# A change to a kernel

A Trainium2 kernel in raw Bass. Each change is traced through the code before it is run; then its result is given, and at the end why.

## The inputs

From the reference program:

~~~python
D_MODEL = 1024
BATCH = 1
SEQ = 256
DEPTH = 1
D_MIX = D_MODEL
D_A = D_MIX // 2
D_B = D_MIX - D_A
N_HEADS_A = 8
HEAD_DIM_A = D_A // N_HEADS_A
N_GROUPS_B = 8
GROUP_DIM_B = D_B // N_GROUPS_B
CHUNK = 128
CONV_WIDTH = 31
D_IN = 2 * D_A + 2 * D_B
D_FF = -(-8 * D_MODEL // (3 * 256)) * 256
N_MOD = 6
EPS = 1e-6
CHUNK_2 = 64
MIX_WIDTH = D_MODEL
POOL_WIDTH = MIX_WIDTH // 2
POOL_WINDOWS = (2, 4, 8, 16)
POOL_GROUP = POOL_WIDTH // len(POOL_WINDOWS)
ATTN_HEADS = 8
HEAD_DIM = (MIX_WIDTH - POOL_WIDTH) // ATTN_HEADS
ATTN_WIDTH = ATTN_HEADS * HEAD_DIM
IDX_HEADS = 8
IDX_DIM = 64
TOPK_MAX = 256
Q_BLOCK = 128
ROPE_THETA = 10000.0
MEM_TOKENS = 256
MEM_HEADS = 4
MEM_HEAD_DIM = 128
MEM_WIDTH = MEM_HEADS * MEM_HEAD_DIM
N_GROUPS = 4
EXPERTS_PER_GROUP = 8
EXPERT_FF = 256
TOP_K_EXPERTS = 2
OFF_POOL = 0
OFF_Q = OFF_POOL + POOL_WIDTH
OFF_K = OFF_Q + ATTN_WIDTH
OFF_V = OFF_K + ATTN_WIDTH
OFF_QI = OFF_V + ATTN_WIDTH
OFF_KI = OFF_QI + IDX_HEADS * IDX_DIM
def setup_inputs(seed=0):
    out = dict(first_inputs(seed))
    for name, value in second_inputs(seed + 1).items():
        if name != "x":
            out[name + "_2"] = value
    return out
def setup_inputs(seed=0):
    import zlib
    import numpy as np
    out = dict(_drawn_inputs(seed))
    spreads = {}
    factors = {'a_ln_g': 3.538,
     'a_ln_b': 6.143,
     'b_conv_b': 2.86,
     'b_gn_b': 3.435,
     'mix_norm_2': 3.475,
     'pool_scale_2': 3.772,
     'q_norm_2': 8.0,
     'k_norm_2': 8.0,
     'idx_k_norm_2': 3.271,
     'xattn_norm_2': 8.0,
     'mem_norm_2': 8.0,
     'xattn_q_norm_2': 8.0,
     'xattn_k_norm_2': 8.0,
     'ffn_norm_2': 3.016,
     'router_group_b_2': 3.31,
     'router_expert_b_2': 6.293}
    for name, (base, spread) in spreads.items():
        noise = np.random.default_rng([zlib.crc32(name.encode()), seed]).standard_normal(out[name].shape)
        drawn = base * np.exp(spread * noise) if base else spread * noise
        out[name] = __import__('jax').numpy.asarray(drawn.astype(out[name].dtype))
    for name, factor in factors.items():
        out[name] = (out[name] * factor).astype(out[name].dtype)
    return out
~~~

## The kernel

This version passes the check below. Parts that the changes do not touch are left out, as marked.

~~~python
from contextlib import ExitStack
import numpy as np
import concourse.bass as bass
from concourse import mybir
F32 = mybir.dt.float32
F32R = mybir.dt.float32r
ALU = mybir.AluOpType
ACT = mybir.ActivationFunctionType
AX = mybir.AxisListType
P = 128
NT = 2
D = 1024
EPS = 1e-6
# ... lines 14 to 22 left out
class Engine:
    def __init__(self, sem):
        self.sem, self.count, self.items = sem, 0, []
    def do(self, fn, *args, after=(), signal=True, **kw):
        if signal:
            self.count += 1
        if len(args) == 1 and isinstance(args[0], ByRound):
            args = args[0].args
        self.items.append((fn, args, kw, flat(after), signal))
        return (self.sem, self.count) if signal else None
    def dma(self, fn, dst, src, sem, after=()):
        self.items.append((fn, (dst, src), {}, flat(after), sem))
    def last(self):
        return (self.sem, self.count)
    def emit_round(self, eng, i, per_round):
        seen = {}
        for fn, args, kw, after, signal in self.items:
# ... lines 40 to 46 left out
            if signal is True:
# ... lines 48 to 50 left out
    def emit(self, eng):
        seen = {}
        for fn, args, kw, after, signal in self.items:
# ... lines 54 to 58 left out
            if signal is True:
# ... lines 60 to 62 left out
def flat(tokens):
    if tokens is None:
# ... lines 65 to 67 left out
    return [t for part in tokens for t in flat(part)]
# ... lines 69 to 71 left out
class Chunk:
    def __init__(self, view, token):
        self.view, self.ready, self.free = view, token, None
def bc(ap, axis, shape):
    return ap.unsqueeze(axis).to_broadcast(shape)
class Unit:
    def __init__(self, chunk, view, last):
        self.chunk, self.view, self.last = chunk, view, last
        self.hi = self.lo = self.ready = None
def build(nc, A, out):
    ctx = ExitStack()
    with ctx:
# ... lines 84 to 88 left out
        X = sb("X", [P, NT, D])
        XN = sb("XN", [P, NT, D])
        ident = sb("ident", [P, P])
        ones = sb("ones", [P, P])
        Z = sb("Z", [P, NT, NZ])
        SR = sb("SR", [P, 2, 8, 256])
        QT = sb("QT", [P, 4, 256])
        KT = sb("KT", [P, 4, 256])
        PT = sb("PT", [P, 8, 2, P])
        YT = sb("YT", [P, 8, 256])
# ... lines 99 to 103 left out
        st = sb("st", [P, 64])
# ... lines 105 to 115 left out
        CN = sb("CN", [P, 3, 512], F32, first)
        JK = sb("JK", [P, 512], F32, first)
        KI = XN[:, 1, 0:256]
        cr = sb("cr", [P, 8, 32], F32, first)
# ... lines 120 to 129 left out
        ps = [ctx.enter_context(nc.psum_tensor(f"ps{i}", [P, 512], F32)) for i in range(8)]
# ... lines 131 to 137 left out
        bank_free = [None] * 8
# ... lines 139 to 144 left out
        def load(*parts):
            s = slot_turn[0] % len(slots)
            slot_turn[0] += 1
            dmas = [(dst(slots[s]), src) for dst, src in parts]
            slot_count[s] += 16 * len(dmas)
            c = Chunk(slots[s], (slot_sem[s], slot_count[s]))
            stream.append((slot_last[s], dmas, slot_sem[s]))
            slot_last[s] = c
            return c
        def kn(k, n):
            return lambda s: s[:, 0:k * n].rearrange("p (k n) -> p k n", k=k)
        def rows8(w, c0, n, k0, nk):
            return (kn(nk, n), w.rearrange("(p k) n -> p k n", p=P)[:, k0:k0 + nk, c0:c0 + n])
        def rows128(w, c0, n, k0, nk):
            return (kn(nk, n), w.rearrange("(k p) n -> p k n", p=P)[:, k0:k0 + nk, c0:c0 + n])
        def half(w, n, kh, rows=rows8):
            return load(rows(w, 512 * n, 512, 4 * kh, 4))
        small = []
        def const(dst, src, s):
            small.append((dst, src, s))
        def few(s):
            for x in [x for x in small if x[2] is s]:
                small.remove(x)
                stream.append((None, [x[0:2]], s))
        def vop(fn, *args, after=(), chain=True, **kw):
            own = v.last() if chain and v.count else None
            return v.do(fn, *args, after=[own, after], **kw)
# ... lines 172 to 177 left out
        mm, tr = nc.tensor.matmul, nc.tensor.transpose
        act = nc.scalar.activation
        tt, ts, stt = nc.vector.tensor_tensor, nc.vector.tensor_scalar, nc.vector.scalar_tensor_tensor
        red, copy = nc.vector.tensor_reduce, nc.vector.tensor_copy
        s_x, s_c0, s_cb, s_cb2 = sem("s_x"), sem("s_c0"), sem("s_cb"), sem("s_cb2")
# ... lines 183 to 185 left out
        stream.append((None, [(X[:, :, :], A["x"].rearrange("o (t p) d -> p (o t) d", p=P))], s_x))
# ... lines 187 to 204 left out
        for i, n in enumerate(("q_norm_2", "k_norm_2", "idx_k_norm_2")):
# ... lines 206 to 213 left out
        t_cn = gop(nc.gpsimd.memset, CN[:, :, :], 0.0)
        for q in range(3):
            g.dma(nc.gpsimd.dma_start, CN[0:P:32, q, :],
                  A["ada_b"][0, 2048 * q:2048 * q + 2048].rearrange("(j n) -> j n", j=4), s_cb, after=t_cn)
        t_cb = (s_cb, 48)
# ... lines 219 to 221 left out
        t_one = gop(nc.gpsimd.memset, ones[:, :], 1.0)
# ... lines 223 to 225 left out
        def rstd(dst, src, n, after):
            vop(ts, dst, src, 1.0 / n, EPS, ALU.mult, ALU.add, after=after)
# ... lines 228 to 233 left out
        def row_scale():
            vop(tt, rs[:, :], ss[:, :, 0], ss[:, :, 1], ALU.add, after=a.last())
            ss_free[0] = v.last()
            return rstd(rs[:, :], rs[:, :], D, None)
        def scaled(ready):
            out_ = []
            for t in range(NT):
                if t:
                    out_.append(aop(act, XN[:, t, :], X[:, t, :], ACT.Copy, scale=rs[:, t:t + 1],
                                    after=[ready], chain=False))
                else:
                    out_.append(vop(ts, XN[:, t, :], X[:, t, :], rs[:, t:t + 1], None, ALU.mult, after=ready,
                                    chain=False))
            return out_
        def turn_in(src, ready, cols=lambda k: slice(k, D, 8), kks=range(4), banks=None):
            jobs = []
            for kk in kks:
# ... lines 251 to 257 left out
                jobs.append((kk, b, tok))
            return jobs
        cols128 = lambda k: slice(P * k, P * k + P)
        def turn_out(jobs, dst, scale, shift, after, engine="both"):
            done = {}
            for kk, b, tok in jobs:
                these = []
                for k in (2 * kk, 2 * kk + 1):
# ... lines 266 to 268 left out
                    if on_act:
                        if shift is None:
                            these.append(aop(act, dst[:, k, :], src, ACT.Copy, scale=scale[:, k:k + 1],
                                             after=w, chain=False))
                        else:
                            these.append(aop(act, dst[:, k, :], src, ACT.Identity, scale=scale[:, k:k + 1],
                                             bias=shift[:, k:k + 1], after=w, chain=False))
                    elif shift is None:
                        these.append(vop(ts, dst[:, k, :], src, scale[:, k:k + 1], None, ALU.mult,
                                         after=w, chain=False))
                    else:
                        these.append(vop(ts, dst[:, k, :], src, scale[:, k:k + 1], shift[:, k:k + 1],
# ... lines 281 to 284 left out
        op_free = [None]
        def split(src, done, kks=range(4)):
            ready = {}
            for kk in kks:
                ks = slice(2 * kk, 2 * kk + 2)
                t1 = aop(act, AH[:, ks, :], src[:, ks, :], ACT.Copy, after=[done[kk], op_free[0]], chain=False)
                t2 = vop(tt, AL[:, ks, :], src[:, ks, :], AH[:, ks, :].bitcast(F32), ALU.subtract,
                         after=[t1, op_free[0]], chain=False)
# ... lines 293 to 297 left out
        def cut(chunk, n):
            out_ = []
            for i in range(0, n, 1024):
                w = min(1024, n - i)
                out_.append(Unit(chunk, chunk.view[:, i:i + w], i + w >= n))
            units.extend(out_)
            return out_
        def ahead(unit, m=UNITS - 1):
            if unit is not None:
                n_used[0] = units.index(unit) + 1
            upto = n_used[0] - 1 + m
            while n_split[0] <= min(upto, len(units) - 1):
                u = units[n_split[0]]
                i = n_split[0] % UNITS
                w = u.view.shape[1]
                u.index = i
                u.hi, u.lo = HI[:, i, 0:w], LO[:, i, 0:w]
                t1 = aop(act, u.hi, u.view, ACT.Copy, after=[u.chunk.ready, unit_free[i]], chain=False)
                u.ready = vop(tt, u.lo, u.view, u.hi.bitcast(F32), ALU.subtract, after=[t1, unit_free[i]],
                              chain=False)
                if u.last:
                    u.chunk.free = u.ready
                n_split[0] += 1
        def exact(dst, lh, ll, rh, rl, start, stop, after, signal=False):
            pe.do(mm, dst, lh, rh, start=start, stop=False, signal=False, after=after)
            pe.do(mm, dst, lh, rl, start=False, stop=False, signal=False)
            return pe.do(mm, dst, ll, rh, start=False, stop=stop, signal=signal)
        def declare(w, ns, rows, nk=8, k0=0):
            out_ = []
            for n in ns:
                us = []
                for kh in range(nk // 4):
                    c = load(rows(w, 512 * n, 512, k0 + 4 * kh, 4))
                    us += cut(c, 2048)
                out_.append((n, us))
            return out_
        def project(strips, ready, evac, bias=None, background=None, k0=0, banks=None):
            for n, us in strips:
                bb = [take(banks), take(banks)]
                if bias is not None:
                    for t in range(NT):
                        pe.do(mm, ps[bb[t]][:, :], ones[0:1, :], bias.view[0:1, 512 * n:512 * n + 512], start=True,
                              stop=False, signal=False, after=[bias.ready, t_one, bank_free[bb[t]]])
                for i, u in enumerate(us):
                    ahead(u)
                    for t in range(NT):
                        for j in range(2):
                            k = 2 * i + j
                            last = i == len(us) - 1 and j == 1
                            x = slice(512 * j, 512 * j + 512)
                            tok = exact(ps[bb[t]][:, :], AH[:, k0 + k, P * t:P * t + P], AL[:, k0 + k, P * t:P * t + P],
                                        u.hi[:, x], u.lo[:, x], k == 0 and bias is None, last,
                                        [ready[k0 + k], u.ready, bank_free[bb[t]]], signal=last or (t == 1 and j == 1))
                        if i == len(us) - 1:
                            evac_tok = tok
                            if t == 0:
                                first_tok = tok
                    unit_free[u.index] = tok
                    if background is not None:
                        next(background, None)
                for t in range(NT):
                    bank_free[bb[t]] = evac(n, t, bb[t], (first_tok, evac_tok)[t])
            op_free[0] = tok
            return tok
# ... lines 362 to 383 stand in the diff
                r = 32 * (j0 + h)
                for k in range(8):
                    tok = pe.do(mm, ps[b][64 * h:64 * h + 64, k:k + 1], CN[r:r + 1, q, k:512:8],
                                ones[r:r + 1, 0:1], start=True, stop=True, signal=(k == 7),
                                after=[ready, t_one, bank_free[b]])
            t = aop(act, colv[:, dst, :], ps[b][:, 0:8], ACT.Copy, after=[tok, free], chain=False)
            bank_free[b] = t
            return t
        def spread(q, j0, ready, n):
            b = take()
            r = 32 * (j0 + n)
            tok = pe.do(mm, ps[b][:, :], ones[r:r + 1, :], CN[r:r + 1, q, :], start=True, stop=True,
                        after=[ready, t_one, bank_free[b]])
# ... lines 397 to 409 left out
            return a.last(), tok
        w_in = A["w_in"].rearrange("o k n -> (o k) n")
        w_kv = A["xattn_wkv_2"].rearrange("o k n -> (o k) n")
        w_out = A["w_out"].rearrange("o k n -> (o k) n")
        def part(strips, w, n, kh):
            if kh == 0:
                strips.append((n, []))
            strips[-1][1].extend(cut(half(w, n, kh), 2048))
# ... lines 418 to 450 stand in the diff
            for n in range(2):
                t_x2 = squares(t, n, cx)
        vop(tt, rs[:, :], ss[:, :, 0], ss[:, :, 1], ALU.add, after=t_x2)
# ... lines 454 to 460 stand in the diff
        for kk, b, tok in jobs:
            t1 = vop(copy, XT[:, 2 * kk:2 * kk + 2, :], ps[b][:, :].rearrange("p (k n) -> p k n", k=2), after=tok,
                     chain=False)
# ... lines 464 to 470 stand in the diff
        ahead(None, 2)
        done = {}
        for kk in range(4):
            done[kk] = [vop(ts, XT[:, k, :], XT[:, k, :], colv[:, 4, k:k + 1], colv[:, 0, k:k + 1], ALU.mult,
                            ALU.add, after=[t_m1, t_sh1, t_xt], chain=False) for k in (2 * kk, 2 * kk + 1)]
        t_op = split(XT, done)
        BC = XN[:, :, :].rearrange("p t (a n) -> p (t a) n", n=512)
        bcs = []
        for i, n in enumerate(("a_ln_g", "a_ln_b", "b_gn_g", "b_gn_b")):
            bcs.append((BC[:, i, :], A[n].to_broadcast([P, 512]), s_bc))
# ... lines 481 to 489 left out
        t_pad = gop(nc.gpsimd.memset, YC[:, :, 0:30], 0.0, after=[t_op[7], t_op[5], t_op[3], t_op[1]])
# ... lines 491 to 494 left out
        tok = pe.do(tr, ps[b][:, 128:136], YT[0:8, 4, 0:P], ident[0:8, 0:8])
# ... lines 496 to 499 left out
        bank_free[b] = [t_cw, t_bs]
        WT = flat2(KT[:, :, :]).rearrange("p (h s) -> p h s", h=8)
        t_wT = []
        for hh in range(2):
            b = take()
            for h in range(4):
                tok = pe.do(tr, ps[b][:, h * P:(h + 1) * P], wsv[:, 4 * hh + h, :], ident[:, :],
                            signal=(h == 3), after=[t_ws, bank_free[b]])
            t = aop(act, WT[:, 4 * hh:4 * hh + 4, :], ps[b][:, :].rearrange("p (h s) -> p h s", h=4), ACT.Copy,
# ... lines 509 to 514 stand in the diff
        def by_channel(strips, i):
            for n, us in strips:
                for q, u in enumerate(us):
                    ahead(u)
                    for ct in range(4):
                        for j in range(2):
                            k = 2 * q + j
                            x = slice(512 * j + P * ct, 512 * j + P * ct + P)
                            tok = exact(ps[bb[ct]][:, 256 * i:256 * i + 256], u.hi[:, x], u.lo[:, x], AH[:, k, :],
                                        AL[:, k, :], k == 0, k == 7, [t_op[k], u.ready, bank_free[bb[ct]]],
# ... lines 525 to 532 stand in the diff
            t1 = aop(act, SG[:, ct, :], ps[b][:, 256:512], ACT.Sigmoid, bias=bcol[:, 4 + ct:5 + ct],
                     after=[toks[1, ct], c2], chain=False)
            t2 = vop(stt, YC[:, ct, 30:286], ps[b][:, 0:256], bcol[:, ct:ct + 1], SG[:, ct, :],
# ... lines 536 to 541 stand in the diff
        def taps(lo, hi):
            for j in range(lo, hi):
                for ct in range(4):
                    src = YC[:, ct, j:j + 256]
                    if j == 0:
                        prev[ct] = vop(ts, CV[:, ct, :], src, cw[:, ct, 0:1], cw[:, ct, 31:32], ALU.mult, ALU.add,
                                       after=[t_y[ct], t_cw, c2, t_pad], chain=False)
                    else:
                        prev[ct] = vop(stt, CV[:, ct, :], src, cw[:, ct, j:j + 1], CV[:, ct, :], ALU.mult, ALU.add,
                                       after=prev[ct], chain=False)
        def tap_steps(n):
            for j in range(0, TAPS, n):
                taps(j, min(j + n, TAPS))
                yield
        t_u = {}
        def in_out(n, t, b, tok):
            t_u[n, t] = aop(act, (U, V)[n][:, t, :], ps[b][:, :], ACT.Gelu, after=[tok], chain=False)
            return t_u[n, t]
        def token_norm():
            for t in range(NT):
                vop(nc.vector.bn_stats, st[:, 8 + 6 * t:14 + 6 * t], V[:, t, :], after=t_u[1, t], chain=False)
            for t in range(NT):
                for n in range(2):
                    aop(act, JK[:, :], MX[:, t, 512 * n:512 * n + 512], ACT.Square,
                        accum_out=mst[:, 2 * t + n:2 * t + n + 1], after=[cm.ready])
            for t in range(NT):
                vop(nc.vector.bn_aggr, st[:, 20 + 2 * t:22 + 2 * t], st[:, 8 + 6 * t:14 + 6 * t], chain=(t == 0))
            vop(ts, st[:, 24:26], st[:, 21:24:2], 1.0, EPS, ALU.mult, ALU.add)
            yield
            vop(tt, mst[:, 4:6], m4[:, :, 0], m4[:, :, 1], ALU.add, after=a.last())
            vop(ts, mst[:, 4:6], mst[:, 4:6], 1.0 / D, EPS, ALU.mult, ALU.add)
            aop(act, st[:, 24:26], st[:, 24:26], ACT.Sqrt, after=v.last(), chain=False)
            t1 = aop(act, mst[:, 4:6], mst[:, 4:6], ACT.Sqrt, after=v.last(), chain=False)
            yield
            vop(nc.vector.reciprocal, st[:, 24:26], st[:, 24:26], after=t1)
            vop(nc.vector.reciprocal, mst[:, 4:6], mst[:, 4:6], chain=False)
            t1 = v.last()
            for t in range(NT):
                box["mx", t] = aop(act, MX[:, t, :], MX[:, t, :], ACT.Copy, scale=mst[:, 4 + t:5 + t], after=t1,
                                   chain=False)
                vop(ts, V[:, t, :], V[:, t, :], st[:, 20 + 2 * t:21 + 2 * t], st[:, 24 + t:25 + t],
                    ALU.subtract, ALU.mult, chain=(t == 0), after=t1)
                gop(nc.gpsimd.tensor_tensor, V[:, t, :], V[:, t, :], BC[:, 0, :], ALU.mult, after=[v.last(), t_bc])
                box["v", t] = gop(nc.gpsimd.tensor_tensor, V[:, t, :], V[:, t, :], BC[:, 1, :], ALU.add)
            yield
            jobs = turn_in(lambda t: MX[:, t, :], [box["mx", t] for t in range(NT)])
            cm.free = jobs[-1][2]
            box["mt"] = turn_out(jobs, HM, gcol[:, 4, :], None, c1, engine="act")
            yield
        def mixing():
            for t in range(NT):
                b = take()
                for h in range(8):
                    tok = pe.do(mm, ps[b][:, 64 * h:64 * h + 64], WT[:, h, :], V[:, t, 64 * h:64 * h + 64],
                                start=True, stop=True, signal=(h == 7), after=[box["v", t], t_wT, bank_free[b]])
                y3 = Y[:, t, 0:512].rearrange("p (h d) -> p h d", h=8)
                vop(tt, y3, ps[b][:, :].rearrange("p (h d) -> p h d", h=8), bc(bs[:, :], 2, [P, 8, 64]),
                    ALU.add, after=[tok, t_bs], chain=False)
                bank_free[b] = v.last()
                gop(nc.gpsimd.tensor_tensor, Y[:, t, 0:512], Y[:, t, 0:512], U[:, t, :], ALU.mult,
                    after=[v.last(), t_u[0, t]])
                yield
            for t in range(NT):
                aop(act, JK[:, :], Y[:, t, 0:512], ACT.Square, accum_out=st2[:, t:t + 1], after=g.last())
            yield
        def key_norm():
            vop(ts, mst[:, 8:16], mst[:, 8:16], 1.0 / P, EPS, ALU.mult, ALU.add, after=box["km"])
            t1 = aop(act, mst[:, 8:16], mst[:, 8:16], ACT.Sqrt, after=v.last(), chain=False)
            yield
            vop(nc.vector.reciprocal, mst[:, 8:16], mst[:, 8:16], after=t1)
            for t in range(NT):
                k3 = KS[:, t, :].rearrange("p (h d) -> p h d", h=4)
                vop(tt, k3, k3, bc(mst[:, 8 + 4 * t:12 + 4 * t], 2, [P, 4, P]), ALU.mult, chain=(t == 0))
            box["ks"] = v.last()
            yield
        sg_ = st[:, 32:48].rearrange("p (t c) -> p t c", t=2)
        sv_ = st[:, 48:64].rearrange("p (t c) -> p t c", t=2)
        yb4 = Y[:, :, 512:1024].rearrange("p t (c d) -> p t c d", c=8)
        tm4 = TM[:, :, :].rearrange("p t (c d) -> p t c d", c=8)
        def group_norm():
            bbs = []
            for t in range(NT):
                b = take()
                for ct in range(4):
                    tok = pe.do(tr, ps[b][:, ct * P:(ct + 1) * P], CV[:, ct, t * P:(t + 1) * P], ident[:, :],
                                signal=(ct == 3), after=[prev, bank_free[b]])
                bbs.append((b, tok))
                vop(red, sg_[:, t, :], ps[b][:, :].rearrange("p (c d) -> p c d", c=8), AX.X, ALU.add, after=tok)
            box["cv"] = tok
            vop(ts, st[:, 32:48], st[:, 32:48], 1.0 / 64, None, ALU.mult)
            for t in range(NT):
                b = bbs[t][0]
                vop(tt, yb4[:, t], ps[b][:, :].rearrange("p (c d) -> p c d", c=8), bc(sg_[:, t, :], 2, [P, 8, 64]),
                    ALU.subtract, chain=(t == 0))
                bank_free[b] = v.last()
                aop(act, TM[:, t, :], Y[:, t, 512:1024], ACT.Square, after=v.last(), chain=False)
            t1 = a.last()
            yield
            for t in range(NT):
                vop(red, sv_[:, t, :], tm4[:, t], AX.X, ALU.add, after=t1, chain=False)
            vop(ts, st[:, 48:64], st[:, 48:64], 1.0 / 64, EPS, ALU.mult, ALU.add)
            t1 = aop(act, st[:, 48:64], st[:, 48:64], ACT.Sqrt, after=v.last(), chain=False)
            yield
            vop(nc.vector.reciprocal, st[:, 48:64], st[:, 48:64], after=t1)
            for t in range(NT):
                vop(tt, yb4[:, t], yb4[:, t], bc(sv_[:, t, :], 2, [P, 8, 64]), ALU.mult, chain=(t == 0))
            for t in range(NT):
                vop(tt, Y[:, t, 512:1024], Y[:, t, 512:1024], BC[:, 2, :], ALU.mult, after=t_bc, chain=(t == 0))
            for t in range(NT):
                vop(tt, Y[:, t, 512:1024], Y[:, t, 512:1024], BC[:, 3, :], ALU.add, chain=(t == 0))
                aop(act, Y[:, t, 512:1024], Y[:, t, 512:1024], ACT.Silu, after=v.last(), chain=False)
            box["bc"] = v.last()
            yield
            for t in range(NT):
                aop(act, JK[:, :], Y[:, t, 512:1024], ACT.Square, accum_out=st2[:, 2 + t:3 + t])
            rstd(st2[:, 4:8], st2[:, 0:4], 512, a.last())
            for t in range(NT):
                for i in range(2):
# ... lines 660 to 690 stand in the diff
                    box["km"] = aop(act, JK[:, P * h:P * h + P], ps[b][:, P * h:P * h + P], ACT.Square,
                                    accum_out=mst[:, 8 + 4 * t + h:9 + 4 * t + h], after=[tok], chain=(h == 0))
# ... lines 693 to 715 stand in the diff
        jobs = turn_in(lambda t: Y[:, t, :], v.last())
        t_op = split(YT, turn_out(jobs, YT, gcol[:, 6, :], None, [c1, c2, t_ytfree]))
        GA = flat2(SR[:, 1, 0:4, :])
        GB = flat2(SR[:, 1, 4:8, :])
        def spread_into(dst, q, j0, ready, free):
            for n in range(2):
                b, tok = spread(q, j0, ready, n)
                d = dst[:, 512 * n:512 * n + 512]
                bank_free[b] = aop(act, d, ps[b][:, :], ACT.Copy, after=[tok, free], chain=False)
# ... lines 725 to 741 left out
        t_ga = spread_into(GA, 1, 0, t_q1, [prev, t_cvfree])
        t_gb = spread_into(GB, 2, 2, t_q2, [t_y])
        project(out_strips, t_op, gated(GA, [t_ga]))
        w_fi = A["w_ffn_in"].rearrange("o k n -> (o k) n")
        w_fo = A["w_ffn_out"].rearrange("o k n -> (o k) n")
        def ffn_units(i):
            cg = load(rows8(w_fi, 256 * i, 256, 0, 8))
            cu = load(rows8(w_fi, DFF + 256 * i, 256, 0, 8))
            co = load((kn(2, D), w_fo[256 * i:256 * i + 256, :].rearrange("(j p) n -> p j n", p=P)))
# ... lines 751 to 758 left out
        t_op = split(YT, turn_out(jobs, YT, colv[:, 4, :], colv[:, 2, :], [t_m2, t_sh2]))
# ... lines 760 to 775 left out
        for i in range(NPAIR + 1):
            if i < NPAIR:
                gu, co = ffn_gu[i], ffn_w[i][2]
                if i + 1 < NPAIR:
                    ffn_w.append(ffn_units(i + 1))
                    nxt = cut(ffn_w[i + 1][0], 2048)
                    outs_next = cut(co, 2048)
                    ffn_gu.append(nxt + cut(ffn_w[i + 1][1], 2048))
                else:
                    outs_next = cut(co, 2048)
                bb = [take(range(4)), take(range(4))]
            for z in range(4):
# ... lines 788 to 798 left out
                for j in range(2):
                    b = bb[j]
                    for kk in range(4):
                        k = 4 * q + kk
                        x = slice(256 * kk + P * j, 256 * kk + P * j + P)
                        tok = exact(ps[b][:, 256 * h:256 * h + 256], u.hi[:, x], u.lo[:, x], AH[:, k, :],
                                    AL[:, k, :], k == 0, k == 7, [t_op[k], u.ready, bank_free[b]],
                                    signal=(kk == 3))
                    if z == 3:
# ... lines 808 to 815 left out
                        pend.append((f, t4))
                unit_free[u.index] = tok
            outs = outs_next
        op_free[0] = tok
# ... lines 820 to 823 left out
        nfg = load((lambda s: s[:, 0:D], A["norm_f_g"].rearrange("(o d) -> o d", o=1).to_broadcast([P, D])))
        w2 = A["w_in_2"].rearrange("o k n -> (o k) n")
        s_qi = declare(w2, [4], rows128)
        ckw = load(rows128(w2, 2560, NZ - 2560, 0, 8))
        u_kw = cut(ckw, 8 * (NZ - 2560))
        s_q = declare(w2, [1], rows128)
        for n in range(2):
            b, tok = spread(0, 2, t_q3, n)
            bank_free[b] = vop(stt, GA[:, 512 * n:512 * n + 512], ps[b][:, :], 1.0,
                               nfg.view[:, 512 * n:512 * n + 512], ALU.add, ALU.mult, after=[tok, nfg.ready],
                               chain=(n == 0))
        nfg.free = v.last()
        t_gb = spread_into(GB, 0, 0, t_q3, v.last())
# ... lines 837 to 846 left out
        t_op = split(YT, turn_out(jobs, YT, gcol[:, 2, :], None, c3))
# ... lines 848 to 854 left out
        RT = CN[:, :, :].rearrange("p a n -> p (a n)")
        CG = RT[:, 0:384].rearrange("p (i t d) -> p i t d", i=3, t=2)
        SN = RT[:, 384:768].rearrange("p (i t d) -> p i t d", i=3, t=2)
# ... lines 858 to 869 left out
        def heads(c0, nh, n, cos, sin, norm):
# ... lines 871 to 873 left out
            hs = st[:, 0:2 * nh].rearrange("p (t h) -> p t h", t=2)
            tz = [t_z[n, t] for t in range(NT)]
            if norm:
# ... lines 877 to 880 left out
                vop(ts, st[:, 0:2 * nh], st[:, 0:2 * nh], 1.0 / 64, EPS, ALU.mult, ALU.add)
                t1 = aop(act, st[:, 0:2 * nh], st[:, 0:2 * nh], ACT.Sqrt, after=v.last(), chain=False)
                yield
# ... lines 884 to 890 left out
            yield
            for t in range(NT):
                vop(tt, zz[t], zz[t], tmp[t], ALU.add, chain=(t == 0))
            if norm:
                vop(nc.vector.reciprocal, st[:, 0:2 * nh], st[:, 0:2 * nh], after=t1)
                for t in range(NT):
                    vop(tt, zz[t], zz[t], bc(hs[:, t, :], 2, [P, nh, 64]), ALU.mult, chain=(t == 0))
            yield
        def mark(name, box):
            box[name] = v.last()
            yield
        project(s_qi, t_op, z_out)
# ... lines 903 to 905 left out
        for t in range(NT):
            b = take()
            for k in range(8):
                x = slice(W72 * k, W72 * k + W72)
                tok = exact(ps[b][:, 0:W72], AH[:, k, P * t:P * t + P], AL[:, k, P * t:P * t + P], u.hi[:, x],
                            u.lo[:, x], k == 0, k == 7, [t_op[k], u.ready, bank_free[b]], signal=(k == 7))
# ... lines 912 to 915 left out
        bg = chainof(heads(2048, 8, 4, rope[:, 0], rope[:, 1], False),
                     heads(2560, 1, 5, CG[:, 2], SN[:, 2], True), mark("qi", box))
        s_k = declare(w2, [2], rows128)
        project(s_q, t_op, z_out, background=bg)
        for _ in bg:
            pass
        for t in range(NT):
            vop(ts, st2[:, 8 + 8 * t:16 + 8 * t], Z[:, t, 2624:2632], float(64 ** -0.5 * 8 ** -0.5), None, ALU.mult,
                chain=False, after=t_z[5, t])
        t_wi = v.last()
        bg = chainof(heads(512, 8, 1, CG[:, 0], SN[:, 0], True), mark("q", box))
        s_v = declare(w2, [3], rows128)
        s_u = declare(w2, [0], rows128)
        project(s_k, t_op, z_out, background=bg)
# ... lines 930 to 940 left out
        QI = YT[:, 4:8, :]
        t_qiT = turn_heads(2048, QI, box["qi"])
        b = take()
        for r in range(2):
            for t in range(NT):
                tok = pe.do(tr, ps[b][0:64, 256 * r + P * t:256 * r + P * t + P], Z[:, t, 2560:2624],
                            ident[:, :], signal=(t == 1), after=[box["qi"], bank_free[b]])
        aop(act, KI[0:64, :], ps[b][0:64, 0:256], ACT.Copy, after=tok, chain=False)
        t_ki = aop(act, KI[64:128, :], ps[b][0:64, 256:512], ACT.Copy, after=tok, chain=False)
        bank_free[b] = t_ki
        SX = XN[:, 0, :].rearrange("p (a t n) -> p a t n", a=2, t=2)
        def pair_scores(t, W, lhs, rhs, ready, quad, banks=None):
            bb = [take(banks), take(banks)]
            for i in range(2):
                for par in range(2):
                    h = 4 * quad + 2 * i + par
                    tok = pe.do(mm, ps[bb[par]][:, 256 * i:256 * i + W], lhs[64 * par:64 * par + 64, h // 2, P * t:P * t + P],
                                rhs(par, h, W), start=True, stop=True, after=[ready, bank_free[bb[par]]])
            return bb, tok
# ... lines 960 to 962 left out
        for t in range(NT):
            W = P * (t + 1)
            R_ = (R0, R1)[t]
            for quad in range(2):
                bb, tok = pair_scores(t, W, QI, lambda par, h, w: KI[64 * par:64 * par + 64, 0:w], [t_qiT, t_ki], quad)
                for par in range(2):
                    src = ps[bb[par]][:, :].rearrange("p (i n) -> p i n", i=2)[:, :, 0:W]
                    bank_free[bb[par]] = aop(act, R_[:, 4 * quad + par:4 * quad + par + 3:2, 0:W], src, ACT.Relu,
                                             after=[tok, zl, t_mT[7]], chain=False)
            t_rel[t] = a.last()
        def index_scores():
            last = [None, None]
            for h in range(8):
                for t in range(NT):
                    W = P * (t + 1)
                    R_ = (R0, R1)[t]
                    w1 = st2[:, 8 + 8 * t + h:9 + 8 * t + h]
                    if h == 0:
                        last[t] = vop(ts, SX[:, 0, t, 0:W], R_[:, 0, 0:W], w1, None, ALU.mult,
# ... lines 982 to 985 left out
                if h % 2:
                    yield
            for t in range(NT):
                W = P * (t + 1)
                last[t] = vop(nc.vector.memset, SX[0:64, 0, t, W - 64:W], FILL, after=last[t], chain=False)
            for r in range(8):
                for t in range(NT):
                    W = P * (t + 1)
                    last[t] = vop(nc.vector.max, st[:, 48 + 8 * t:56 + 8 * t], SX[:, 0, t, 0:W], after=last[t],
                                  chain=False)
                for t in range(NT):
                    W = P * (t + 1)
                    last[t] = vop(nc.vector.match_replace, out=SX[:, 0, t, 0:W],
                                  in_to_replace=st[:, 48 + 8 * t:56 + 8 * t], in_values=SX[:, 0, t, 0:W],
                                  imm_value=TAKEN, after=last[t], chain=False)
                yield
            for t in range(NT):
                W = P * (t + 1)
                last[t] = vop(ts, SX[:, 1, t, 0:W], SX[:, 0, t, 0:W], -2.0e38, -1.0e30, ALU.is_gt, ALU.mult,
                              after=last[t], chain=False)
            yield
        bg = chainof(bg, heads(1024, 8, 2, CG[:, 1], SN[:, 1], True), mark("k", box), index_scores())
        project(s_v, t_op, z_out, background=bg)
        project(s_u, t_op, z_out, background=bg)
        pm = load((lambda s: s[:, :].rearrange("p (s g t) -> p s g t", s=2, g=4), A["poolm"].rearrange("(s p) g t -> p s g t", p=P)))
        pw = load((lambda s: s[:, 0:512].rearrange("p (g d) -> p g d", g=4), A["pool_w_2"].rearrange("o g c d -> c (o g) d")))
# ... lines 1012 to 1016 left out
        bb, tk = [], []
        for gi in range(4):
            b = take()
            pe.do(mm, ps[b][:, 0:256], Z[:, 0, P * gi:P * gi + P], pm.view[:, 256 * gi:256 * gi + 256], start=True,
                  stop=False, signal=False, after=[t_z[0, 0], t_z[0, 1], pm.ready, bank_free[b]])
            tok = pe.do(mm, ps[b][:, P:256], Z[:, 1, P * gi:P * gi + P],
                        pm.view[:, 1024 + 256 * gi + P:1024 + 256 * gi + 256], start=False, stop=True)
            t1 = aop(act, MT[:, gi, :], ps[b][:, 0:256], ACT.Copy, after=[tok, zl], chain=False)
            bank_free[b] = t1
            tk.append(t1)
        pm.free = tok
        for gi in range(4):
            b = take()
            tok2 = pe.do(mm, ps[b][:, 0:256], pw.view[:, P * gi:P * gi + P], MT[:, gi, :], start=True, stop=True,
# ... lines 1031 to 1034 left out
            pool_done[gi // 2].append(t_pool)
        pw.free = tok2
        for _ in range(4):
            next(bg, None)
        t_op = split(YT, pool_done, kks=(0, 1))
        project(s_pool, t_op, added(False), background=bg)
        for _ in bg:
            pass
        t_sel = v.last()
        t_qT = turn_heads(512, QT, box["q"])
        t_kT = turn_heads(1024, KT, box["k"])
# ... lines 1046 to 1101 left out
        for t in range(NT):
            W = P * (t + 1)
            for quad in range(2):
                bb, tok = pair_scores(t, W, QT, lambda par, h, w: KT[64 * par:64 * par + 64, h // 2, 0:w],
# ... lines 1106 to 1121 left out
        t_op = split(YT, {2: t1, 3: t1}, kks=(2, 3))
        project(s_attn, t_op, added(), k0=4)
# ... lines 1124 to 1128 left out
        t_op = split(YT, turn_out(jobs, YT, gcol[:, 3, :], None, c3))
        t_rs = row_scale()
        QS = Z[:, :, 0:512]
# ... lines 1132 to 1139 left out
        for t in range(NT):
            q3 = QS[:, t, :].rearrange("p (h d) -> p h d", h=4)
            vop(tt, q3, q3, bc(st2[:, 4 * t:4 * t + 4], 2, [P, 4, P]), ALU.mult, chain=(t == 0))
        t_qk, _ = heads_turned(QS, v.last(), QT, xqk[:, 0:1])
# ... lines 1144 to 1161 left out
        t_op = split(YT, {0: t1, 1: t1}, kks=(0, 1))
# ... lines 1163 to 1235 left out
        aop(act, w2t, w2t, ACT.Exp, after=v.last())
        vop(ts, w1t, w2t, 1.0, None, ALU.add, after=a.last())
# ... lines 1238 to 1253 left out
        tok = pe.do(mm, ps[b][:, 32:64], ones[:, :], As[:, 0, :], start=False, stop=True)
        pe.do(mm, ps[b][:, 64:96], ones[:, :], As[:, 0, :], start=True, stop=False, signal=False)
        tok = pe.do(mm, ps[b][:, 64:96], ones[:, :], As[:, 1, :], start=False, stop=True)
# ... lines 1257 to 1259 left out
        bank_free[b] = vop(tt, rk, rk, ps[b][:, 0:64].rearrange("p (t e) -> p t e", t=2), ALU.add, after=tok)
# ... lines 1261 to 1377 left out
        W = {}
# ... lines 1379 to 1399 left out
        tok = combine(*pend_c)
# ... lines 1401 to 1476 left out
        def _(sp):
# ... lines 1478 to 1486 left out
            with sp.If(many > CAP):
                sp.sem_inc(s_go, 1)
                with sp.Fori(0, NEXP) as i:
                    sp.wait_ge(lp.sem, i * lp.count + 1)
                    e = i
                    sp.dma_start(kn(8, 256)(wg_), W_g[bass.ds(e, 1)].rearrange("o (p k) f -> p (o k) f", p=P)).then_inc(s_w, 16)
                    sp.dma_start(kn(8, 256)(wu_), W_u[bass.ds(e, 1)].rearrange("o (p k) f -> p (o k) f", p=P)).then_inc(s_w, 16)
                    sp.dma_start(kn(2, D)(wd_), W_d[bass.ds(e, 1)].rearrange("o (p j) d -> p (o j) d", p=P)).then_inc(s_w, 16)
# ... lines 1495 to 1498 left out
        def _(pool):
# ... lines 1500 to 1505 left out
        def _(eng):
# ... lines 1507 to 1513 left out
        def _(dve):
# ... lines 1515 to 1519 left out
        def _(te):
# ... lines 1521 to 1563 left out
~~~

## The check

Each version is built for the chip and then run in the instruction-level simulator with its race detector on. The run must end, and the outputs must be finite and agree with the reference within bounds. A version can fail by a data race, a semaphore race, a deadlock, NaN or inf, wrong values, a read of memory that it has not written, or a refusal by the build. The simulator fills memory that was never written with NaN and refuses most reads of bytes that still belong to an earlier tile. The race detector takes semaphore waits and drains, with what follows from them, as order. Queue order serves between TensorE's matmuls and transposes, except in the row-tile case below; on another engine it does not order a compute instruction's write after an earlier compute instruction's read, whatever the distance. It also counts as data races, when nothing orders them, two engines on one PSUM bank and 32-partition quadrant, reads included; two matmuls from different row tiles of one tiling mode into one bank and quadrant; and two Pool instructions in which different Q7 cores both read or both write the same 16 partitions, the cores being counted from each operand's start partition. A wait on an engine's compute instruction covers its earlier compute instructions. Most reads of SBUF or PSUM bytes last written under another tensor's name are refused, padding included.

## Change 1, to the kernel above

~~~diff
--- before.py
+++ after.py
@@ -362,22 +362,37 @@
         flat2 = lambda ap: ap.rearrange("p a b -> p (a b)")
         t_sil = aop(act, ccol[:, :], ccol[:, :], ACT.Silu, after=c0)
         t_cr = vop(copy, cr[:, :, :], bc(ccol[:, :], 2, [P, 8, 32]), after=t_sil)
+        box = {}
         pool_banks[0] = list(range(7))
-        def ada_half(w, q, kh):
-            return (q, kh, [half(w, 4 * q + j, kh) for j in range(4)])
-        def ada(part, dst=None, bias=None):
-            q, kh, cs = part
-            for k in range(4):
+        def chainof(*gens):
+            for x in gens:
+                yield from x
+        def side_by_side(*gens):
+            while gens:
+                alive = []
+                for x in gens:
+                    if next(x, alive) is not alive:
+                        alive.append(x)
+                gens = alive
+                if gens:
+                    yield
+        ada_list = []
+        def ada_load(w, q, ks):
+            for k in ks:
+                ada_list.append((k, load((lambda s: s[:, :], w.rearrange("(p k) n -> p k n", p=P)
+                                          [:, k, 2048 * q:2048 * q + 2048]))))
+        def ada(dst, bias, box_name):
+            for _ in range(8):
+                k, c = ada_list.pop(0)
                 for j in range(4):
-                    tok = pe.do(mm, ps[7][32 * j:32 * j + 32, :], cr[:, 4 * kh + k, :],
-                                cs[j].view[:, k * 512:(k + 1) * 512], start=(kh == 0 and k == 0),
-                                stop=(kh == 1 and k == 3), signal=(k == 3), after=[t_cr, cs[j].ready, bank_free[7]])
-                    if k == 3:
-                        cs[j].free = tok
-            if kh == 1:
-                bank_free[7] = vop(tt, CN[:, dst, :], ps[7][:, :], CN[:, dst, :], ALU.add, after=[tok, bias],
-                                   chain=False)
-                return bank_free[7]
+                    tok = pe.do(mm, ps[7][32 * j:32 * j + 32, :], cr[:, k, :], c.view[:, 512 * j:512 * j + 512],
+                                start=(k == 0), stop=(k == 7), signal=(j == 3),
+                                after=[t_cr, c.ready, bank_free[7]])
+                c.free = tok
+                if k == 7:
+                    box[box_name] = bank_free[7] = vop(tt, CN[:, dst, :], ps[7][:, :], CN[:, dst, :], ALU.add,
+                                                       after=[tok, bias], chain=False)
+                yield
         def columns(q, j0, ready, dst, free=None):
             b = take()
             for h in range(2):
@@ -418,33 +433,25 @@
         def bias_row():
             return load((lambda s: s[0:1, 0:1024], A["b_in"][:, 0:1024]))
         in_v, in_g, in_u, in_w, kv_k, kv_v, out_strips = [], [], [], [], [], [], []
-        p1 = ada_half(A["ada_w"], 0, 0)
+        ada_load(A["ada_w"], 0, range(4))
         few(s_c2)
-        p2 = ada_half(A["ada_w"], 0, 1)
+        ada_load(A["ada_w"], 0, range(4, 8))
         part(in_v, w_in, 2, 0)
         part(in_v, w_in, 2, 1)
-        part(in_g, w_in, 3, 0)
         few(s_c3)
-        p3 = ada_half(A["ada_w"], 1, 0)
-        part(in_g, w_in, 3, 1)
-        brow = bias_row()
-        part(in_u, w_in, 1, 0)
-        p4 = ada_half(A["ada_w"], 1, 1)
-        part(in_u, w_in, 1, 1)
-        brow2 = bias_row()
-        part(in_w, w_in, 0, 0)
-        cm = load((kn(2, D), A["mem_2"].rearrange("o (t p) d -> p (o t) d", p=P)))
-        p5 = ada_half(A["ada_w"], 2, 0)
-        part(in_w, w_in, 0, 1)
-        part(kv_k, w_kv, 0, 0)
-        p6 = ada_half(A["ada_w"], 2, 1)
-        part(kv_k, w_kv, 0, 1)
-        part(kv_v, w_kv, 1, 0)
-        p7 = ada_half(A["ada_f_w"], 0, 0)
-        part(kv_v, w_kv, 1, 1)
-        part(out_strips, w_out, 0, 0)
-        p8_ = ada_half(A["ada_f_w"], 0, 1)
-        part(out_strips, w_out, 0, 1)
+        halves = [(in_g, w_in, 3, 0), (in_g, w_in, 3, 1), (in_u, w_in, 1, 0), (in_u, w_in, 1, 1),
+                  (in_w, w_in, 0, 0), (in_w, w_in, 0, 1), (kv_k, w_kv, 0, 0), (kv_k, w_kv, 0, 1),
+                  (kv_v, w_kv, 1, 0), (kv_v, w_kv, 1, 1), (out_strips, w_out, 0, 0), (out_strips, w_out, 0, 1)]
+        for i, h in enumerate(halves):
+            w, q = ((A["ada_w"], 1), (A["ada_w"], 2), (A["ada_f_w"], 0))[i // 4]
+            ada_load(w, q, range(2 * (i % 4), 2 * (i % 4) + 2))
+            if i == 2:
+                brow = bias_row()
+            if i == 4:
+                brow2 = bias_row()
+            part(*h)
+            if i == 3:
+                cm = load((kn(2, D), A["mem_2"].rearrange("o (t p) d -> p (o t) d", p=P)))
         part(out_strips, w_out, 1, 0)
         part(out_strips, w_out, 1, 1)
         for t in range(NT):
@@ -454,7 +461,9 @@
         ss_free[0] = v.last()
         rstd(rs[:, :], rs[:, :], D, None)
         t_xn = scaled(v.last())
-        ada(p1)
+        ad = ada(0, t_cb, "q0")
+        for _ in range(4):
+            next(ad)
         jobs = turn_in(lambda t: XN[:, t, :], t_xn)
         XT = SR[:, 0, :, :]
         t_xt = []
@@ -464,7 +473,9 @@
             bank_free[b] = t1
             t_xt.append(t1)
         t_xnfree = jobs[-1][2]
-        t_q0 = ada(p2, 0, t_cb)
+        for _ in ad:
+            pass
+        t_q0 = box["q0"]
         t_sc1 = columns(0, 2, t_q0, 1)
         t_sh1 = columns(0, 0, t_q0, 0)
         t_m1 = modscale(4, 1, 0, [t_sc1, c1])
@@ -509,6 +520,7 @@
                     after=tok, chain=False)
             bank_free[b] = t
             t_wT.append(t)
+        ad = chainof(ada(1, t_cb, "q1"), ada(2, t_cb, "q2"), ada(0, (s_cb2, 16), "q3"))
         t_y = []
         bb = [take() for _ in range(4)]
         toks = {}
@@ -525,8 +537,8 @@
                                         signal=(j == 1))
                         toks[i, ct] = tok
                     unit_free[u.index] = tok
+                    next(ad)
         by_channel(in_v, 0)
-        ada(p3)
         by_channel(in_g, 1)
         for ct in range(4):
             b = bb[ct]
@@ -536,6 +548,8 @@
                      ALU.add, ALU.mult, after=[t1, c2, t_pad], chain=False)
             bank_free[b] = [t1, t2]
             t_y.append(t2)
+        a.dma(nc.scalar.dma_start, CN[0:P:32, 0, :], A["ada_f_b"][0, 0:2048].rearrange("(j n) -> j n", j=4), s_cb2,
+              after=[t_sh1, t_sc1])
         for dst, src, s in bcs:
             a.dma(nc.scalar.dma_start, dst, src, s, after=t_xnfree)
         prev = [None] * 4
@@ -660,31 +674,16 @@
                     vop(ts, Y[:, t, 512 * i:512 * i + 512], Y[:, t, 512 * i:512 * i + 512],
                         st2[:, 4 + 2 * i + t:5 + 2 * i + t], None, ALU.mult, chain=(t == 0 and i == 0))
             yield
-        def chainof(*gens):
-            for x in gens:
-                yield from x
-        def side_by_side(*gens):
-            while gens:
-                alive = []
-                for x in gens:
-                    if next(x, alive) is not alive:
-                        alive.append(x)
-                gens = alive
-                if gens:
-                    yield
         MX = cm.view[:, 0:2048].rearrange("p (t d) -> p t d", t=2)
         HM = PT[:, :, :, :].rearrange("p a b c -> p (a b c)").rearrange("p (k n) -> p k n", k=8)
         m4 = mst[:, 0:4].rearrange("p (t n) -> p t n", t=2)
         KS = flat2(YT[:, 0:4, :]).rearrange("p (t n) -> p t n", t=2)
-        box = {}
         cv = tap_steps(3)
-        project(in_u, t_op, in_out, bias=brow, background=cv)
+        project(in_u, t_op, in_out, bias=brow, background=side_by_side(ad, cv))
         brow.free = op_free[0]
-        t_q1 = ada(p4, 1, t_cb)
-        project(in_w, t_op, in_out, bias=brow2, background=side_by_side(token_norm(), cv))
+        project(in_w, t_op, in_out, bias=brow2, background=side_by_side(ad, token_norm(), cv))
         brow2.free = op_free[0]
         t_mT = split(HM, box["mt"])
-        ada(p5)
         def kv_out(n, t, b, tok):
             if n == 0:
                 for h in range(4):
@@ -693,23 +692,17 @@
                 return aop(act, KS[:, t, :], ps[b][:, :], ACT.Copy, after=[tok, t_ytfree], chain=False)
             box["vm"] = aop(act, VM[:, t, :], ps[b][:, :], ACT.Copy, after=tok, chain=False)
             return box["vm"]
-        project(kv_k, t_mT, kv_out, background=side_by_side(mixing(), cv))
-        t_q2 = ada(p6, 2, t_cb)
-        bg = side_by_side(key_norm(), chainof(cv, group_norm()))
+        project(kv_k, t_mT, kv_out, background=side_by_side(ad, mixing(), cv))
+        bg = side_by_side(ad, key_norm(), chainof(cv, group_norm()))
         project(kv_v, t_mT, kv_out, background=bg)
         t_vm = box["vm"]
         t_km, t_kst = heads_turned(KS, box["ks"], KM, xqk[:, 1:2])
-        a.dma(nc.scalar.dma_start, CN[0:P:32, 0, :], A["ada_f_b"][0, 0:2048].rearrange("(j n) -> j n", j=4), s_cb2,
-              after=[t_sh1, t_sc1])
-        next(bg, None)
-        ada(p7)
-        next(bg, None)
+        t_q1, t_q2 = box["q1"], box["q2"]
         t_sh2 = columns(1, 2, t_q1, 2)
         t_sc2 = columns(2, 0, t_q2, 3)
-        next(bg, None)
-        t_q3 = ada(p8_, 0, (s_cb2, 16))
         for _ in bg:
             pass
+        t_q3 = box["q3"]
         pool_banks[0] = list(range(8))
         t_cvfree, t_bcfree = box["cv"], box["bc"]
         ahead(None, 3)
~~~

### Trace

1. Hunks in order.
 - Hunk 1: `box`, `chainof` and `side_by_side` move up. `ada_half`/`ada` become `ada_load` (one k row of 2048 columns per slot) and a generator `ada` (4 matmuls into `ps[7]` per step).
 - Hunk 2: the load stream is reordered, with two ada chunks before each weight half in `halves`, `brow` at i=2, `brow2` at i=4 and `cm` after i=3.
 - Hunks 3 and 4: q0 is consumed as 4+4 steps.
 - Hunks 5 and 6: `ad` chains q1, q2 and q3; `by_channel` calls `next(ad)` once per unit.
 - Hunk 7: the `ada_f_b` DMA into `CN[0:P:32, 0, :]` moves up.
 - Hunks 8 and 9: `ad` becomes the first background of four projects, and `t_q1`, `t_q2`, `t_q3` come from `box`.

2. Are the new ada operands right? The old chunk j at local k held `(p k)` row 4*kh+k, columns 512*(4q+j). The new chunk holds row k, columns 2048q to 2048q+2048, and slice 512*j gives the same columns. Slot width is 2048, as `kn(2, D)` needs. The stationary `cr[:, k, :]` is the same value. Shapes are [128,32] by [128,512], legal.

3. PSUM flags: `start=(k == 0)` for j=0..3 writes partitions 32j to 32j+31, one quadrant each. The PSUM page of the Trainium skill clears bits per bank and quadrant, so the four groups are independent. All use K=128, so these are column tiles. `pool_banks[0] = list(range(7))` keeps bank 7 apart until after `for _ in bg`. The next group's k=0 waits `bank_free[7]`, the DVE add. Closed.

4. CN plane 0: the moved DMA overwrites what `columns(0, ...)` read. It waits `[t_sh1, t_sc1]`, ACT copies that themselves waited on those matmuls. `after=[tok, bias]` with `(s_cb2, 16)` orders the q3 add after the DMA. That DMA is issued on ACT after the `by_channel` evacuations, while the q3 add comes many units later. Closed. Rows 1..31 of each group stay as before.

5. Count of generator steps: `cut(half, 2048)` gives two units of 1024, so each strip has 4 units. `ad` needs 24 steps: in_v 4, in_g 4 (q1); in_u 4, in_w 4 (q2); kv_k 4, kv_v 4 (q3). `next(ad)` inside `by_channel` runs 8 times, no StopIteration. Discarding a `side_by_side` wrapper does not close `ad`, since it is called through `next`. `box["q1"]` exists by unit 7.

6. Now the slots. `load` assigns slots in rotation, and each load waits for the previous holder's `free`. Chunk numbers from the first ada load:
 - q0: 0-7. in_v: 8, 9.
 - i=0: ada 10, 11, g0 12. i=1: 13, 14, g1 15.
 - i=2: 16, 17, brow 18, u0 19. i=3: 20, 21, u1 22, cm 23.
 - i=4: 24, 25, brow2 26, w0 27. i=5: 28, 29, w1 30.
 - i=6: 31, 32, kv_k0 33. i=7: 34, 35, kv_k1 36.

 With N slots, chunk m can load only after chunk m-N is free.

7. First trips: units 0..3 (in_v) consume ada 10, 11, 13, 14. Units 4..7 consume 16, 17, 20, 21. Weight chunks are freed at their split, ahead of use (`u.chunk.free = u.ready`); g1 at 15 is split by about unit 4. Nothing old is held here, so a moderate N works.

8. Middle trip: in_u, units 8..11. In `project` the order per unit is `exact`, then `next(background, None)`. Ada steps at units 8, 9, 10 take chunks 24, 25, 28. `brow.free = op_free[0]` is the last matmul of unit 11, behind the ada matmuls of chunk 28 in the PE queue. Chunk 18 is therefore held until 28 has been loaded: this needs N of at least 11. In the old stream brow was 16 and unit 11 needed only chunk 22, so 7 sufficed.

9. Next trip: in_w, units 12..15. Ada steps take 31, 32, 34, 35. `cm.free = jobs[-1][2]` is set in `token_norm`'s fourth step, at unit 15. The call is `side_by_side(ad, token_norm(), cv)`, so `ad` goes first: four matmuls waiting for chunk 35 enter PE before the MX transposes. PE matmuls keep program order. Chunk 23 is freed only after 35 has arrived: chunk 23+N must not be 35 or earlier, so N is at least 13. The old stream had cm at 25, and the ada chunks after in_w were consumed after the transposes; the tightest old holder was brow2 at 23 against w1 at 30, so 8 was enough.

10. Can 13 slots exist? The slot list is left out, but bytes bound it. Printed per-partition sizes, without `st`, `CN`, `JK` and `cr`: X 8192, XN 8192, ident and ones 1024, Z 2*2632*4 = 21056 (NZ-2560 = 72, from columns up to 2632), SR 16384, QT and KT 8192, PT 8192, YT 8192: 79424. AH and AL, 8x256 fp32 each, add 16384: 95808. HI and LO are `UNITS` deep, 1024 wide; `ahead(None, 3)` needs at least 3: 24576, giving 120384. Usable SBUF is about 208 KiB, leaving about 92,500, which is 11 slots of 8192 with about 2,400 bytes for everything else. Thirteen need 106496. They do not fit, unless the unseen slot list borrows another tensor's bytes.

11. Could the later load slip past the blocked one? `stream` is one list, filled in order with `slot_last[s]` as wait. Its issuing lines are left out. If one queue issues it, every load behind the wait stands still. With N of 10 or less the stall is already at brow: the load of chunk 18+N waits for the matmul in `brow.free`, which sits behind the ada step waiting for chunk 28. With N=11 brow clears, and chunk 34 waits for cm (23), while PE at unit 14 waits for 34 before the transposes.

12. Could ACT or DVE free cm otherwise? Only `cm.free` counts, and it is a PE token. No other assignment appears. The cycle is PE ada matmul, chunk load, slot holder's free, later PE matmul.

13. Weighing: operand, PSUM and CN checks close. The slot rotation makes a wait cycle through brow or cm for every slot count that the printed sizes admit, independent of timing. The remaining doubt is the unseen slot list and the issuing queue. The forecast is a hang.

Verdict before the run: it deadlocks (chance of passing: 22 in 100).

### Result

The version deadlocked.

~~~text
DeadlockException: Deadlock detected!
simulate(): machine quiescent with 40 timeline(s) still parked — deadlock:
  core 0 I-117: parked on SemWait { wait: SyncWait { sync_type: semaphore, id: 100, ant_name: Some("s_pe"), wait_mode: sem_ge_imm, wait_value: Some(67), wait_reg: None }, receive_overhead_ns: 0 }
  core 0 I-1846: parked on SemWait { wait: SyncWait { sync_type: semaphore, id: 102, ant_name: Some("s_act"), wait_mode: sem_ge_imm, wait_value: Some(34), wait_reg: None }, receive_overhead_ns: 11 }
  core 0 I-3916: parked on SemWait { wait: SyncWait { sync_type: semaphore, id: 108, ant_name: Some("s_slot4"), wait_mode: sem_ge_imm, wait_value: Some(64), wait_reg: None }, receive_overhead_ns: 29 }
~~~

## Trying a fix

Step 8 finds it. I-117's s_pe 67 matches brow.free, 19 signals before by_channel, 40 in it, 8 in in_u; s_slot4 64 matches ada chunk 28 with a likely eight slots. Reordering holders keeps the interleaving; brow2 and cm carry the same fault. The message names no owner for I-1846.

~~~diff
--- before.py
+++ after.py
@@ -446,10 +446,9 @@
             w, q = ((A["ada_w"], 1), (A["ada_w"], 2), (A["ada_f_w"], 0))[i // 4]
             ada_load(w, q, range(2 * (i % 4), 2 * (i % 4) + 2))
-            if i == 2:
-                brow = bias_row()
-            if i == 4:
-                brow2 = bias_row()
             part(*h)
             if i == 3:
+                brow = bias_row()
+            if i == 5:
+                brow2 = bias_row()
                 cm = load((kn(2, D), A["mem_2"].rearrange("o (t p) d -> p (o t) d", p=P)))
         part(out_strips, w_out, 1, 0)
~~~

brow, brow2 and cm become chunks 22, 29 and 30, so with eight slots they gate 30, 37 and 38. Before their releases PE needs only 26, 34 and 35. The matmuls through unit 23 find every earlier slot released in turn if UNITS is three or four. No space is added. The remaining doubts are the unprinted slot list and a race in the moved work that the deadlock hid. Chance of passing: 84 in 100.

The patched version passed the check.

The pass, not repeated on a chip, confirms that moving the three holders cures the wait cycle. It does not prove the `brow2` and `cm` moves singly. That there are eight slots, that one queue issues the loads in order, and that 19 signals come before `by_channel`, rests partly on left-out lines. `cm`, now 30, waits for `brow`'s slot, so its load does not overlap in_u. `brow.free = op_free[0]` stays late; the bias matmuls could free both rows sooner.

## Why change 1 failed

Where one queue issues the loads in order, a slot's next load must not be, or stand ahead of, a load that PE needs before the matmul recorded in the holder's `free`. The rule comes from the code's waits and from PE matmuls keeping program order, as the Trainium skill states. The kernel before the change held the same `free` lines, but in_u ran with `cv` alone: its units needed loads only up to 22, while brow (16) blocked 24. A chip would hang too.

The trace in hindsight. Steps 8 and 9 decided it, and both recounts hold: 18+N must exceed 28, and 23+N must exceed 35. The arithmetic of step 10 holds too (about 92,500 bytes, 11 slots), but steps 10 and 11 rested on the left-out slot list, the inferred sizes of AH, AL, HI and LO, and an assumed single load queue. The run stopped at brow, so it did not reach step 9's cm stall. With eight slots cm at 23 would block 31, which PE needs at unit 12. In the patched version cm at 30 blocks 38, beyond 35, the last ada load that PE takes before the MX transposes.

To carry over. When background work that consumes loads is interleaved into an in-order PE queue, number the loads and check, for each slot holder, that its freeing matmul does not stand behind one that needs the holder's successor in that slot or, where one queue issues the loads in order, a later load.
